# A change to a kernel

A Trainium2 kernel in raw Bass. Each change is traced through the code before it is run; then its result is given, and at the end why.

## The inputs

From the reference program:

~~~python
D_MODEL = 1024
BATCH = 1
SEQ = 512
DEPTH = 1
D_INNER = 2 * D_MODEL
D_ATTN = D_INNER // 2
D_SSM = D_INNER - D_ATTN
SB_HEAD_DIM = 64
SB_HEADS = D_ATTN // SB_HEAD_DIM
SSM_HEAD_DIM = 64
SSM_HEADS = D_SSM // SSM_HEAD_DIM
SSM_GROUPS = 2
SSM_STATE = 128
CONV_WIDTH = 4
SSD_CHUNK = 128
Q_BLOCK = 128
NORM_EPS = 1e-6
D_XBC = D_SSM + 2 * SSM_GROUPS * SSM_STATE
D_PROJ = 4 * D_ATTN + D_XBC + SSM_HEADS + D_SSM
DT_MIN = 1e-3
DT_MAX = 1e-1
DEPTH_2 = 2
ROPE_THETA = 500000.0
D_FF = 4 * D_MODEL
N_EVEN = (DEPTH_2 + 1) // 2
N_ODD = DEPTH_2 // 2
A_HEADS = 8
A_HEAD_DIM = 64
A_WIDTH = A_HEADS * A_HEAD_DIM
A_ROT_DIM = A_HEAD_DIM // 4
IDX_HEADS = 16
IDX_DIM = 64
TOPK_MAX = 256
B_GROUPS = 8
B_GROUP_DIM = 64
B_WIDTH = B_GROUPS * B_GROUP_DIM
CONV_WIDTH_2 = 3
EVEN_COLS = (A_WIDTH, A_WIDTH, A_WIDTH,
             IDX_HEADS * IDX_DIM, IDX_DIM, IDX_HEADS,
             B_WIDTH, B_WIDTH, B_WIDTH)
EVEN_IN_WIDTH = sum(EVEN_COLS)
EVEN_OUT_WIDTH = A_WIDTH + B_WIDTH
def setup_inputs(seed=0):
    out = dict(first_inputs(seed))
    for name, value in second_inputs(seed + 1).items():
        if name != "x":
            out[name + "_2"] = value
    return out
def setup_inputs(seed=0):
    import zlib
    import numpy as np
    out = dict(_drawn_inputs(seed))
    spreads = {}
    factors = {'conv_b': 4.149,
     'norm_mix_post_2': 3.173,
     'norm_ffn_pre_2': 3.345,
     'norm_ffn_post_2': 3.465,
     'odd_q_norm_2': 8.0,
     'odd_kv_norm_2': 4.819}
    for name, (base, spread) in spreads.items():
        noise = np.random.default_rng([zlib.crc32(name.encode()), seed]).standard_normal(out[name].shape)
        drawn = base * np.exp(spread * noise) if base else spread * noise
        out[name] = jnp.asarray(drawn.astype(out[name].dtype))
    for name, factor in factors.items():
        out[name] = (out[name] * factor).astype(out[name].dtype)
    return out
~~~

## The kernel

This version passes the check below. Parts that the changes do not touch are left out, as marked.

~~~python
import math
from contextlib import ExitStack
import concourse.bass as bass
from concourse import mybir
F32 = mybir.dt.float32
F32R = mybir.dt.float32r
I32 = mybir.dt.int32
ACT = mybir.ActivationFunctionType
ALU = mybir.AluOpType
AX = mybir.AxisListType.X
P = 128
SEQ = 512
DM = 1024
TT = SEQ // P
KT = DM // P
UNIT = 2048
# ... lines 17 to 20 left out
H1 = 16
HD = 64
GROUPS = 2
HG = H1 // GROUPS
XBC_T = 12
# ... lines 26 to 28 left out
C_QK = 96
# ... lines 30 to 39 left out
IDX_AT = {1: 0, 2: 256, 3: 640}
def phase_table():
    def rounds(n):
# ... lines 43 to 51 stand in the diff
    ]
    unit, free, full, table = 0, [0] * 4, [0] * 4, {}
    for name, units, (f, g) in rows:
        table[name] = (unit, list(free), list(full), units)
        unit += units
        free = [a + b for a, b in zip(free, f)]
        full = [a + b for a, b in zip(full, g)]
# ... lines 59 to 70 left out
def build_program(nc, x, c, w_ada, b_ada, norm_in_gain, w_in, conv_w, conv_b, dt_bias, a_log, d_skip,
# ... lines 72 to 75 left out
    PH = phase_table()
# ... lines 77 to 79 left out
    def S(name):
        if name not in sems:
            sems[name] = ctx.enter_context(nc.semaphore(name))
        return sems[name]
    cursor = [(nc.sbuf_base + 63) // 64 * 64]
    def at(name, shape, dtype=F32, offset=None):
        size = 4
        for n in shape[1:]:
            size *= n
        if offset is None:
            offset = cursor[0]
            cursor[0] += (size + 31) // 32 * 32
        return nc.alloc_sbuf_tensor_at(name, shape, dtype, offset=offset)
    wraw = [at(f"wraw{s}", [P, UNIT]) for s in range(2)]
    whi = [at(f"whi{s}", [P, UNIT], F32R) for s in range(2)]
    wlo = [at(f"wlo{s}", [P, UNIT], F32R) for s in range(2)]
    hhi = at("hhi", [P, KT, SEQ], F32R)
    hlo = at("hlo", [P, KT, SEQ], F32R)
    xres = at("xres", [P, TT, DM])
    ident = at("ident", [P, P])
# ... lines 100 to 103 left out
    neg_ge = at("neg_ge", [P, P], F32R)
    neg_one = at("neg_one", [P, P], F32R)
    mask_t = at("mask_t", [P, P], F32R)
    mask_q = at("mask_q", [P, P], F32R)
# ... lines 108 to 113 stand in the diff
    stat = at("stat", [P, 16, TT])
    rstd = at("rstd", [P, 16, TT])
    stat0 = at("stat0", [P, 16, TT])
    eps = at("eps", [P, 1])
    cact = at("cact", [P, KT])
    small = at("small", [P, 64])
    cosq = at("cosq", [P, TT, 8])
    sinq = at("sinq", [P, TT, 8])
# ... lines 122 to 128 left out
        return at(name, shape, dtype, offset=A0 + int(kb * KB))
# ... lines 130 to 146 left out
    vo = arena("vo", [P, TT, DM], 32)
# ... lines 148 to 151 left out
    za = arena("za", [P, TT, DM], 16)
    mix = arena("mix", [P, TT, DM], 16)
    xbc = arena("xbc", [P, XBC_T, SEQ + 3], 68)
    dts = arena("dts", [P, 6, TT * H1], 92.5)
    conv_acc = arena("conv_acc", [P, 2, SEQ], 94)
    zs = xres
    yt = arena("yt", [P, TT, DM], 0)
# ... lines 159 to 161 left out
    b_tm = arena("b_tm", [P, TT, 2 * P], 60)
# ... lines 163 to 167 left out
    qi_tm = arena("qi_tm", [P, TT, DM], 0)
    qk_tm = arena("qk_tm", [P, TT, DM], 16)
    kiw = arena("kiw", [P, TT, 144], 32)
# ... lines 171 to 177 left out
    rt = arena("rt", [P, 4, TT * H1 * 8], 94)
# ... lines 179 to 206 left out
    PDT = ctx.enter_context(nc.psum_tensor("PDT", [P, 4, SEQ], F32))
    PM = ctx.enter_context(nc.psum_tensor("PM", [P, 4, SEQ], F32))
    PD = [PDT[:, b, :] for b in range(4)]
    PX = [PM, PDT]
    C_C, C_CW, C_CB, C_SBG, C_SSG, C_MIX, C_FFN = 0, 8, 56, 68, 76, 84, 100
# ... lines 212 to 222 left out
    w_even_v, w_eo_v = kmajor(even_w_in_2[0]), kmajor(even_w_out_2[0])
# ... lines 224 to 227 left out
    def wview(t, kn, n):
        return t[:, 0:kn * n].rearrange("p (k n) -> p k n", k=kn)
# ... lines 230 to 239 left out
    def phase_done(eng, name):
        names = list(PH)
        after = PH[names[names.index(name) + 1]][1]
        for b in range(4):
            if after[b] > PH[name][1][b]:
                eng.wait_ge(S(f"bank_free{b}"), after[b])
    def full_wait(eng, name, b, r, unit):
        if b < 3:
            eng.wait_ge(S(f"bank_full{b}"), r + (PH[name][2][b] + 1))
        else:
# ... lines 250 to 257 stand in the diff
                  ("C", 1), ("C", 2), ("C", 3)]
    block = ctx.enter_context(nc.Block())
    @block.sync
    def _(sp):
        def load(dst, src, sem="params"):
            sp.dma_start(dst, src).then_inc(S(sem), 16)
        def unit(u, par, kn, n, src):
            if not isinstance(u, int) or u >= 2:
                sp.wait_ge(S("w_split"), u - 1)
            sp.dma_start(wview(wraw[par], kn, n), src).then_inc(S(f"w_loaded{par}"), 16)
        def columns(name, w, n_chunks, c0, k0=0):
            u0 = PH[name][0]
            def body(i):
                cc = c0 + i * 512 if isinstance(i, int) else sp.snap(i * 512 + c0)
                for h in range(2):
                    par = (u0 + h) % 2
                    unit(i * 2 + (u0 + h), par, 4, 512,
                         w[:, k0 + 4 * h:k0 + 4 * h + 4, bass.ds(cc, 512)])
            loop(sp, n_chunks, body)
# ... lines 277 to 328 left out
        u0 = PH["dt"][0]
        unit(u0, u0 % 2, 8, 16, w_in_v[:, :, 4 * DM + 1536:4 * DM + 1552])
        columns("z_attn", w_in_v, 2, 3 * DM)
        columns("wout_a", w_out_v, 2, 0)
        columns("wout_s", w_out_v, 2, 0, k0=8)
# ... lines 334 to 342 stand in the diff
        columns("v2", w_even_v, 1, DM)
        columns("gates", w_even_v, 3, 2640)
        sp.wait_ge(S("first_out"), TT)
# ... lines 346 to 354 left out
        u0 = PH["dq"][0]
        for h in range(2):
            unit(u0 + h, (u0 + h) % 2, 4, Q_RANK, w_dq_v[:, 4 * h:4 * h + 4, :])
        u0 = PH["dkv"][0]
        for h in range(2):
            unit(u0 + h, (u0 + h) % 2, 4, 288, w_dkv_v[:, 4 * h:4 * h + 4, :])
        u0 = PH["uq"][0]
        for n in range(3):
            unit(u0 + n, (u0 + n) % 2, 3, 512, w_uq_v[:, :, 512 * n:512 * n + 512])
        u0 = PH["ukv"][0]
# ... lines 365 to 367 left out
        sp.wait_ge(S("tr_read"), TR["lat"][0])
# ... lines 369 to 377 left out
    def _(pe):
        mm = nc.tensor.matmul
        def bank_wait(name, b, r):
            pe.wait_ge(S(f"bank_free{b}"), r + PH[name][1][b])
        def unit_wait(u):
            pe.wait_ge(S("w_split"), u + 1)
        def tm(bank, n, act, k0, ws, kn, nn, c0, start, stop, t):
            hi, lo = act
            wh, wl = wview(whi[ws], kn, nn), wview(wlo[ws], kn, nn)
            for k in range(kn):
                sth, stl = hi[:, k0 + k, t * P:t * P + P], lo[:, k0 + k, t * P:t * P + P]
                mm(bank, sth, wh[:, k, c0:c0 + n], start=start and k == 0, stop=False)
                mm(bank, sth, wl[:, k, c0:c0 + n], start=False, stop=False)
                last = mm(bank, stl, wh[:, k, c0:c0 + n], start=False, stop=stop and k == kn - 1)
            return last
        def fm(bank, act, k0, ws, f, start, stop):
            hi, lo = act
            wh, wl = wview(whi[ws], 4, 512), wview(wlo[ws], 4, 512)
# ... lines 396 to 401 left out
        def full(last, b):
            last.then_inc(S("w_used" if b == 3 else f"bank_full{b}"), 1)
        def two_units(name, first, r, i, stride, feature_major, n=512):
            u0 = PH[name][0] + first
            for h in range(2):
                unit_wait(i * stride + (u0 + h))
                for b in range(4):
                    if h == 0:
                        bank_wait(name, b, r)
                    if feature_major:
                        last = fm(PD[b], (hhi, hlo), 4 * h, (u0 + h) % 2, b, h == 0, h == 1)
                    else:
                        last = tm(PD[b][:, 0:n], n, (hhi, hlo), 4 * h, (u0 + h) % 2, 4, n, 0, h == 0, h == 1, b)
                    if h == 1:
                        full(last, b)
                if h == 0:
# ... lines 418 to 425 stand in the diff
                    last = nc.tensor.transpose(PM[:, k % 4, t * P:t * P + P], src(t, k), ident[:, :])
                last.then_inc(S("tr_done"), 1)
        def tile_transposes(name):
            for n in range(2 * TT):
                t, q = n // 2, n % 2
                pe.wait_ge(S(f"{name}_made"), t + 1)
                pe.wait_ge(S("tr_read"), max(TR[name][0], TR[name][0] + n - 3))
# ... lines 433 to 436 left out
        def transposed(name, nk):
            pe.wait_ge(S("tr_read"), TR[name][0] + nk)
        def mlp(name, layer):
# ... lines 440 to 442 left out
            def down(par, first, r, i, m):
                pe.wait_ge(S("hidden_ready"), m * 4 + (32 * layer + 4))
                for h in range(2):
                    unit_wait(i * 8 + (u0 + first + h))
                    for b in range(4):
                        bank_wait(name, b, r + h)
# ... lines 449 to 463 left out
        def ada(name, j, first, chi, clo):
            for h in range(2):
# ... lines 466 to 469 left out
                wh, wl = wview(whi[u % 2], 4, 512), wview(wlo[u % 2], 4, 512)
# ... lines 471 to 490 left out
        def sb_scores(h):
            p0, ft = HD * (h % 2), h // 2
            for n, blocks in enumerate(SB_CHUNKS):
                if h:
                    pe.wait_ge(S("sb_weights"), 3 * (h - 1) + n + 1)
# ... lines 496 to 502 left out
        def sb_tails(h):
            for n, blocks in enumerate(SB_CHUNKS):
# ... lines 505 to 516 left out
                last.then_inc(S("sb_tail"), 1)
        def sb_values(h):
            if h >= 2:
                pe.wait_ge(S("sb_out"), h - 1)
            pe.wait_ge(S("sb_weights"), 3 * h + 3)
            for t in range(TT):
                for s in range(t + 1):
                    cj, cc = SB_AT[s]
                    a = SB_FIRST[cj] + cc + (t - s) * P
                    last = mm(PM[:, 3, (h % 2) * 256 + t * HD:(h % 2) * 256 + t * HD + HD], sb_w[:, a:a + P],
                              vo[:, s, h * HD:h * HD + HD], start=s == 0, stop=s == t)
# ... lines 528 to 544 stand in the diff
                last = tm(PD[b], 512, (hhi, hlo), 4 * h, u % 2, 4, 512, 0, h == 0, h == 1, b)
            if h == 1:
                full(last, b)
            elif b == 3:
                last.then_inc(S("w_used"), 1)
        for h in range(H1):
            sb_scores(h)
            if h:
                sb_values(h - 1)
            piece(*SB_PIECES[3 * h])
# ... lines 555 to 567 stand in the diff
        mm(PM[:, 3, 128:192], ones[:, :], dts[:, 1, :], start=True, stop=True).then_inc(S("scan_cum"), 1)
        for g in range(GROUPS):
            for t in range(TT):
# ... lines 571 to 580 stand in the diff
            pe.wait_ge(S("ldm_made"), t + 1)
            if n:
                pe.wait_ge(S("scan_dec"), n)
            for h in range(HG):
# ... lines 585 to 590 stand in the diff
            first, *rest = step_pieces(n)
            piece(*first)
            if t:
# ... lines 594 to 617 left out
        for p in SCAN_PIECES[3 * TT:]:
            piece(*p)
        pe.wait_ge(S("y_ssm_made"), TT)
        transposes("y_ssm", 8, lambda t, k: yt[:, t, k * P:k * P + P])
        transposed("y_ssm", 8)
# ... lines 623 to 634 stand in the diff
        transposed("ki", 1)
        for h in range(H1):
            p0 = HD * (h % 2)
            for t in range(1, TT):
                if h:
                    pe.wait_ge(S("idx_relu"), 3 * (h - 1) + t)
                mm(PM[:, t - 1, 0:(t + 1) * P], qit[p0:p0 + HD, h // 2, t * P:t * P + P],
                   kit[p0:p0 + HD, 0:(t + 1) * P], start=True, stop=True).then_inc(S("idx_dots"), 1)
# ... lines 643 to 645 left out
        pe.wait_ge(S("qk_roped"), 1)
# ... lines 647 to 709 left out
        u0 = PH["uq"][0]
# ... lines 711 to 715 left out
        u0 = PH["ukv"][0]
# ... lines 717 to 728 left out
        def turn_qk(h, m):
            pe.wait_ge(S("tr_read"), TR["heads"][0] + 2 * h + m)
            for t in range(TT):
                src = k_tm[:, t, h, :] if m else q_tm[:, t, h * C_QK:h * C_QK + C_QK]
# ... lines 733 to 759 left out
    def _(act):
        def hi(i, base, stride):
            if isinstance(i, int) and i * stride + base >= PH["end"][0]:
                return
            act.wait_ge(S(f"w_loaded{base % 2}"), i * (8 * stride) + 16 * (base // 2 + 1))
            if base >= 2:
                act.wait_ge(S("w_used"), i * stride + (base - 1))
            nc.scalar.activation(whi[base % 2][:, :], wraw[base % 2][:, :], ACT.Copy).then_inc(S("w_hi"), 1)
        def rounds(name, n, dst=None, func=ACT.Copy, scale=1.0, unrolled=False):
            u0 = PH[name][0]
            def body(i):
                hi(i, u0 + 1, 2)
                hi(i, u0 + 2, 2)
                for b in range(4):
                    if dst is not None:
                        full_wait(act, name, b, i, i * 2 + (u0 + 1))
                        nc.scalar.activation(dst(i, b), PD[b], func, scale=scale).then_inc(S(f"bank_free{b}"), 1)
            if unrolled:
                for i in range(n):
                    body(i)
            else:
                loop(act, n, body)
        def split_tiles(name, nk, gain, k0, after):
            act.wait_ge(S("w_used"), PH[after][0])
            for k in range(nk):
# ... lines 785 to 794 stand in the diff
            n = n_squares[0]
            if n >= 2:
                act.wait_ge(S("squares"), n - 1)
            nc.scalar.activation(junk[:, n % 2, 0:src.shape[1]], src, ACT.Square, accum_out=total)\
                .then_inc(S("squares"), 1)
            n_squares[0] += 1
        def inverse_rms(s, t, src, d=DM, first_half=False):
# ... lines 802 to 809 left out
        def half_square(s, t, src):
            square(src, stat0[:, s, t:t + 1])
            act.wait_ge(S("squares"), n_squares[0])
# ... lines 813 to 822 stand in the diff
                else:
                    if t == 0:
                        act.wait_ge(S("w_used"), PH[after][0])
                    for q in range(2):
                        n = 2 * t + q
                        act.wait_ge(S("tr_done"), TR[name][0] + n + 1)
                        nc.scalar.activation(hhi[:, 4 * q:4 * q + 4, t * P:t * P + P],
                                             PM[:, n % 4, :].rearrange("p (k c) -> p k c", k=4), ACT.Copy)\
                            .then_inc(S("tr_hi"), 1)
        def output_layer(name, s, m):
# ... lines 833 to 835 left out
            for b in range(4):
                full_wait(act, name, b, 0, u0 + 1)
                half_square(s, b, PD[b])
                nc.scalar.activation(m[:, b, 0:512], PD[b], ACT.Copy).then_inc(S(f"bank_free{b}"), 1)
            hi(0, u0 + 3, 0)
            hi(0, u0 + 4, 0)
        def second_half(name):
            def result(t):
                full_wait(act, name, t, 1, PH[name][0] + 3)
                return PD[t]
            return result
        def mlp(name, layer):
            u0 = PH[name][0]
            def up(first, r, i, m):
# ... lines 850 to 852 left out
                def relu(b):
                    full_wait(act, name, b, r, i * 8 + (u0 + first + 1))
# ... lines 855 to 884 left out
        def mlp_sums(name, s):
            for h in range(2):
                def result(t):
# ... lines 888 to 915 left out
        def sb_head(h):
# ... lines 917 to 922 left out
            if h:
                act.wait_ge(S("sb_tail"), 3 * h)
            for n in range(3):
                a = slice(SB_FIRST[n], SB_FIRST[n] + SB_WIDE[n])
                act.wait_ge(S("sb_softplus"), 3 * h + n + 1)
                nc.scalar.activation(sb_hi[:, a], sb_l[:, a], ACT.Copy).then_inc(S("sb_high"), 1)
# ... lines 929 to 932 left out
            for n in range(3):
                a = slice(SB_FIRST[n], SB_FIRST[n] + SB_WIDE[n])
                act.wait_ge(S("sb_tail"), 3 * h + n + 1)
                nc.scalar.activation(sb_w[:, a], PM[:, n, 0:SB_WIDE[n]], ACT.Exp).then_inc(S("sb_weights"), 1)
            after_piece(*SB_PIECES[3 * h + 2])
        def after_piece(name, r, h, b):
# ... lines 939 to 941 left out
            if h == 1 and name != "z_attn":
                full_wait(act, name, b, r, u)
                if name == "xbc":
                    dst = xbc[:, 4 * r + b, 3:SEQ + 3]
                else:
                    dst = (zs if name == "z_ssm" else mix)[:, b, 512 * r:512 * r + 512]
                nc.scalar.activation(dst, PD[b], ACT.Copy).then_inc(S(f"bank_free{b}"), 1)
        hi(0, PH["xbc"][0] + 1, 0)
        nc.scalar.preload_act_table_set("natural_log_exp_and_others")
        for h in range(H1):
            sb_head(h)
        act.wait_ge(S("dt_clamped"), 1)
        nc.scalar.activation(dts[:, 0, :], dts[:, 0, :], ACT.Exp).then_inc(S("dt_exp"), 1)
# ... lines 955 to 991 stand in the diff
                act.wait_ge(S("scan_diag"), n - 1)
            nc.scalar.activation(dec[n % 2][:, :, :].rearrange("p h l -> p (h l)"),
                                 PM[:, 0:2, :].rearrange("p a b -> p (a b)"), ACT.Exp).then_inc(S("scan_dec"), 1)
# ... lines 995 to 1004 left out
        u0 = PH["wout_s"][0]
# ... lines 1006 to 1009 left out
                    act.wait_ge(S("x2_made"), t + 1)
                    half_square(3, t, xres[:, t, 0:512])
# ... lines 1012 to 1020 stand in the diff
            if h >= 2:
                act.wait_ge(S("idx_sum"), 3 * (h - 1))
# ... lines 1023 to 1028 left out
        act.wait_ge(S("idx_sum"), 3 * H1)
        rounds("gates", 3, lambda i, b: [gb[:, b, :], gc[:, b, 2:SEQ + 2], xi[:, b, :]][i], unrolled=True)
        copy_tiles("qk", 8, lambda k: qkt[:, k, :], lambda k: HD ** -0.5 if k < 4 else 1.0)
        act.wait_ge(S("w_used"), PH["wo2"][0])
        for f in range(4):
            act.wait_ge(S("conv2_out"), f + 1)
            nc.scalar.activation(hhi[:, 4 + f, :], ca[:, f, :], ACT.Copy).then_inc(S("conv2_hi"), 1)
# ... lines 1036 to 1045 left out
        def turned(n, pt):
# ... lines 1047 to 1049 left out
            nc.scalar.activation(pt[n % 2][:, 0:SEQ], PX[n % 2][:, 0, :], ACT.Copy).then_inc(S("att_pt"), 1)
# ... lines 1051 to 1060 left out
        for name, dst, n in (("dq", cq, Q_RANK), ("dkv", kva, KV_RANK + 32)):
# ... lines 1062 to 1074 left out
        u0 = PH["uq"][0]
# ... lines 1076 to 1081 left out
        u0 = PH["ukv"][0]
# ... lines 1083 to 1104 left out
    def _(pool):
        g = nc.gpsimd
        def lo(i, base, stride):
            if base >= PH["end"][0]:
                return
            pool.wait_ge(S("w_hi"), i * stride + (base + 1))
            g.tensor_tensor(wlo[base % 2][:, :], wraw[base % 2][:, :], fl(whi[base % 2][:, :]), ALU.subtract)\
                .then_inc(S("w_split"), 1)
# ... lines 1113 to 1155 left out
        g.memset(xbc[:, :, 0:3], 0.0).then_inc(S("pads"), 1)
        pairs("xbc", 3)
        pairs("z_ssm", 2)
        lo(0, PH["dt"][0] + 1, 0)
# ... lines 1160 to 1167 stand in the diff
                            fill=DROPPED, base=0, pattern=[[-1, P]], channel_multiplier=1)\
                .then_inc(S("score_masked"), 1)
        pairs("qk2", 2)
# ... lines 1171 to 1191 left out
    def _(dve):
        v = nc.vector
        chained = [0]
        def link(ins):
            chained[0] += 1
            ins.then_inc(S("dve_chain"), 1)
            dve.wait_ge(S("dve_chain"), chained[0])
        def split_tiles(name, nk, gain, k0):
            for k in range(nk):
                dve.wait_ge(S("tr_hi"), TR[name][1] + k + 1)
                v.scalar_tensor_tensor(out=hlo[:, k0 + k, :], in0=PM[:, k % 4, :], scalar=gain(k),
                                       in1=fl(hhi[:, k0 + k, :]), op0=ALU.mult, op1=ALU.subtract)\
                    .then_inc(S("tr_read"), 1)
        def norm_tiles(s, order, first, onto_x, name, row_wait):
            dve.wait_ge(S("row_pre"), row_wait)
            for step, t in order:
                if step == "first":
                    first(t)
                elif step == "A":
                    dve.wait_ge(S(f"rms{s}"), t + 1)
                    onto_x(t)
                elif step == "B":
                    dve.wait_ge(S(f"rms{s + 1}"), t + 1)
                    v.scalar_tensor_tensor(out=xn[:, t, :], in0=xres[:, t, :], scalar=rstd[:, s + 1, t:t + 1],
                                           in1=row_c[:, :], op0=ALU.mult, op1=ALU.mult)\
                        .then_inc(S(f"{name}_made"), 1)
                else:
                    for q in range(2):
                        n = 2 * t + q
                        dve.wait_ge(S("tr_hi"), TR[name][1] + n + 1)
# ... lines 1222 to 1228 stand in the diff
            sb = s[:, :, :].unsqueeze(2).to_broadcast(shape)
            x1, x2 = view[:, :, :, 0:half], view[:, :, :, half:2 * half]
            t = [tmp[:, j, 0:n].rearrange("p (a h d) -> p a h d", a=TT, h=heads) for j in range(4)]
            v.tensor_tensor(t[0], x1, cb, ALU.mult)
            v.tensor_tensor(t[1], x2, sb, ALU.mult)
# ... lines 1234 to 1240 stand in the diff
        dve.wait_ge(S("tr_done"), 2)
        v.tensor_copy(col_a[:, 0:ROWS_A], PM[:, 2, 0:ROWS_A])
        v.tensor_copy(col_b[:, 0:ROWS_B], PM[:, 2, P:P + ROWS_B]).then_inc(S("tr_read"), 1)
# ... lines 1244 to 1254 left out
        for j, c0 in enumerate((DM, DM + 512, 0, 512)):
            full_unit = PH["ada_ss"][0] + 2 * j + 2
            dve.wait_ge(S("w_used"), full_unit)
            v.tensor_tensor(mod[:, c0:c0 + 512], PD[j], b_row[:, c0:c0 + 512], ALU.add).then_inc(S(f"bank_free{j}"), 1)
            if j < 2:
                dve.wait_ge(S(f"bank_free{j}"), 1)
# ... lines 1261 to 1272 left out
        for t in range(TT):
            dve.wait_ge(S("h_scaled"), t + 1)
            v.tensor_tensor(xn[:, t, :], xn[:, t, :], mod[:, 0:DM], ALU.add).then_inc(S("h_made"), 1)
        for j in range(2):
            dve.wait_ge(S("w_used"), PH["ada_g"][0] + 2 * j + 2)
            v.tensor_tensor(gate[:, 512 * j:512 * j + 512], PD[j], row_b[:, 512 * j:512 * j + 512], ALU.add)\
                .then_inc(S(f"bank_free{j}"), 1)
        split_tiles("h", 8, lambda k: 1.0, 0)
        def sb_emit(h):
            dve.wait_ge(S("sb_pv"), h + 1)
            v.tensor_copy(vo[:, :, h * HD:h * HD + HD],
# ... lines 1284 to 1295 stand in the diff
            dve.wait_ge(S(f"bank_free{ct % 4}"), PH["xbc"][1][ct % 4] + ct // 4 + 1)
            if ct == 0:
                dve.wait_ge(S("pads"), 1)
            if ct >= 2:
                dve.wait_ge(S("conv_sum"), ct - 1)
            col = [col_a[:, C_CW + 12 * j + ct:C_CW + 12 * j + ct + 1] for j in range(4)]
            link(v.tensor_scalar(acc, xbc[:, ct, 0:SEQ], col[0], col_a[:, C_CB + ct:C_CB + ct + 1], ALU.mult, ALU.add))
            for j in range(1, 3):
                link(v.scalar_tensor_tensor(out=acc, in0=xbc[:, ct, j:j + SEQ], scalar=col[j], in1=acc,
# ... lines 1305 to 1311 stand in the diff
                dve.wait_ge(S("sb_z"), 3 * h + n + 1)
                if h:
                    dve.wait_ge(S("sb_split"), 3 * (h - 1) + n + 1)
# ... lines 1315 to 1321 stand in the diff
                dve.wait_ge(S("sb_ln"), 3 * h + n + 1)
                v.tensor_tensor(sb_l[:, a], PM[:, n, 0:SB_WIDE[n]], sb_l[:, a], ALU.max).then_inc(S("sb_softplus"), 1)
            for n in range(3):
# ... lines 1325 to 1333 stand in the diff
                               in0=dts[:, 0, :].rearrange("p (t h) -> p t h", t=TT), scalar=-1.0,
                               in1=small[:, 16:32].unsqueeze(1).to_broadcast(rows4), op0=ALU.mult, op1=ALU.mult)\
            .then_inc(S("ld_made"), 1)
        dve.wait_ge(S("rms1"), TT)
        dve.wait_ge(S("scan_cb"), 1)
        for g in range(GROUPS):
# ... lines 1340 to 1349 stand in the diff
        def heads(ap):
            return ap.rearrange("p (h d) -> p h d", d=HD)
# ... lines 1352 to 1356 left out
        split_tiles("y_attn", 8, lambda k: col_a[:, C_SBG + k:C_SBG + k + 1], 0)
        dve.wait_ge(S("cbm_made"), 1)
        dve.wait_ge(S("scan_exps"), 1)
        dve.wait_ge(S("zs_silu"), TT)
        for t in range(TT):
# ... lines 1362 to 1370 left out
            for g in range(GROUPS):
                n = 2 * t + g
                cols = slice(g * 512, g * 512 + 512)
# ... lines 1374 to 1407 left out
        def add_mix(b, i):
            full_wait(dve, "wout_s", b, i, PH["wout_s"][0] + 2 * i + 1)
            cols = slice(512 * i, 512 * i + 512)
            m = mix[:, b, cols]
            v.tensor_tensor(m, PD[b], m, ALU.add).then_inc(S(f"bank_free{b}"), 1)
            dve.wait_ge(S(f"bank_free{b}"), PH["wout_s"][1][b] + i + 1)
            link(v.tensor_tensor(m, m, gate[:, cols], ALU.mult))
            v.tensor_tensor(xres[:, b, cols], xres[:, b, cols], m, ALU.add).then_inc(S("x2_made"), 1)
        for b in range(4):
            add_mix(b, 0)
        def last_norm(t):
            v.scalar_tensor_tensor(out=xres[:, t, :], in0=xres[:, t, :], scalar=rstd[:, 3, t:t + 1], in1=row_a[:, :],
                                   op0=ALU.mult, op1=ALU.mult).then_inc(S("first_out"), 1)
# ... lines 1421 to 1423 left out
        norm_tiles(3, order, lambda t: add_mix(t, 1), last_norm, "mix0", 16)
        def post_norm(s, m, row, sem, psum=None):
            def step(t):
# ... lines 1427 to 1429 left out
                else:
                    dve.wait_ge(S(f"bank_free{t}"), PH[psum][1][t] + 1)
                    for h, src in enumerate((m[:, t, 0:512], PD[t])):
# ... lines 1433 to 1435 left out
                        if h == 0:
                            link(op)
                        else:
                            op.then_inc(S(f"bank_free{t}"), 1)
# ... lines 1440 to 1455 stand in the diff
                r = relu_s[:, h % 2, IDX_AT[t]:IDX_AT[t] + (t + 1) * P]
                sc = score[:, t, 0:(t + 1) * P]
                w = kiw[:, t, 128 + h:129 + h]
# ... lines 1459 to 1475 left out
        for t in range(1, TT):
            dve.wait_ge(S("top_taken"), 3 * (TOPK // 8 - 1) + t)
# ... lines 1478 to 1485 stand in the diff
        link(v.tensor_tensor(gc[:, :, 2:SEQ + 2], gc[:, :, 2:SEQ + 2], xi[:, :, :], ALU.mult))
        for f in range(4):
# ... lines 1488 to 1509 left out
        def emit(n, d, dst):
# ... lines 1511 to 1514 left out
            v.tensor_tensor(dst, PM[:, 3, 256 * s:256 * s + 256].rearrange("p (t d) -> p t d", t=TT),
                            d[:, s, :].unsqueeze(2).to_broadcast([P, TT, HD]), ALU.mult).then_inc(S("att_out"), 1)
# ... lines 1517 to 1577 left out
        u0 = PH["ukv"][0]
# ... lines 1579 to 1596 left out
            v.tensor_copy(kth[h % 2][0:C_QK, :], PDT[0:C_QK, 3, :]).then_inc(S("tr_read"), 1)
# ... lines 1598 to 1612 left out
        last = post_norm(13, mixm, row_a, "post_ffn1")
# ... lines 1614 to 1636 left out
~~~

## The check

Each version is built for the chip and then run in the instruction-level simulator with its race detector on. The run must end, and the outputs must be finite and agree with the reference within bounds. A version can fail by a data race, a semaphore race, a deadlock, NaN or inf, wrong values, a read of memory that it has not written, or a refusal by the build. The simulator fills memory that was never written with NaN and refuses most reads of bytes that still belong to an earlier tile.

## Change 1, to the kernel above

~~~diff
--- before.py
+++ after.py
@@ -43,9 +43,9 @@
         return [n] * 4, [n, n, n, 0]
     rows = [
         ("ada_ss", 8, ([1] * 4, [0] * 4)), ("ada_g", 4, ([1, 1, 0, 0], [0] * 4)), ("q", 4, rounds(2)), ("k", 4, rounds(2)), ("v", 4, rounds(2)),
-        ("xbc", 6, rounds(3)), ("z_ssm", 4, rounds(2)), ("dt", 1, ([1, 0, 0, 0], [0] * 4)),
+        ("xbc", 6, rounds(3)), ("z_ssm", 4, rounds(2)), ("dt", 1, ([0, 0, 0, 2], [0] * 4)),
         ("z_attn", 4, rounds(2)), ("wout_a", 4, rounds(2)),
-        ("wout_s", 4, rounds(2)), ("qi", 4, rounds(2)), ("kiw", 1, rounds(1)), ("qk2", 4, rounds(2)),
+        ("wout_s", 4, rounds(2)), ("kiw", 1, ([0, 0, 0, 1], [0] * 4)), ("qi", 4, rounds(2)), ("qk2", 4, rounds(2)),
         ("v2", 2, rounds(1)), ("gates", 6, rounds(3)), ("wo2", 4, rounds(2)), ("mlp0", 32, rounds(24)),
         ("dq", 2, rounds(1)), ("dkv", 2, rounds(1)), ("uq", 3, rounds(3)),
         ("ukv", 2, ([4] * 4, [4, 4, 4, 2])), ("wo3", 4, rounds(2)), ("mlp1", 32, rounds(24)),
@@ -108,6 +108,7 @@
     scratch = at("scratch", [P, P])
     scratch1 = at("scratch1", [P, P])
     junk = at("junk", [P, 2, DM], mybir.dt.bfloat16)
+    tall = at("tall", [P, SEQ], offset=cursor[0] - 4 * DM)
     sinall = at("sinall", [P, TT, 24])
     col_a = at("col_a", [P, P])
     col_b = at("col_b", [P, 32])
@@ -250,8 +251,10 @@
             eng.wait_ge(S("w_used"), unit + 1)
     def pieces(name, rounds):
         return [(name, r, h, b) for r in range(rounds) for h in range(2) for b in range(4)]
-    SB_PIECES = pieces("xbc", 3) + pieces("z_ssm", 2) + [("dt", 0, 0, 0)] + pieces("z_attn", 1)
+    SB_PIECES = pieces("xbc", 3) + pieces("z_ssm", 2) + [("dt", 0, 0, 3)] + pieces("z_attn", 1)
     SCAN_PIECES = pieces("wout_a", 2)
+    dt_head = SB_PIECES.index(("dt", 0, 0, 3)) // 3
+    assert SB_PIECES.index(("dt", 0, 0, 3)) % 3 < 2
     def step_pieces(n):
         return SCAN_PIECES[(3 * n + 1) // 2:(3 * n + 4) // 2]
     NORM_ORDER = [("A", 0), ("A", 1), ("B", 0), ("A", 2), ("B", 1), ("A", 3), ("B", 2), ("C", 0), ("B", 3),
@@ -334,9 +337,9 @@
         sp.wait_ge(S("y_gated"), TT)
         load(xres[:, :, :], x[0].rearrange("(t p) n -> p t n", p=P), "x_again")
         load(row_c[:, :], norm_mix_pre_2[0].partition_broadcast(P), "row_pre")
-        columns("qi", w_even_v, 2, 1536)
         u0 = PH["kiw"][0]
         unit(u0, u0 % 2, 8, 80, w_even_v[:, :, 2560:2640])
+        columns("qi", w_even_v, 2, 1536)
         phase_done(sp, "ada_g")
         load(row_b[:, :], norm_mix_post_2[0].partition_broadcast(P), "row_mix0")
         columns("qk2", w_even_v, 2, 0)
@@ -418,8 +421,8 @@
                     last.then_inc(S("w_used"), 1)
         def chunks(name, n, feature_major):
             loop(pe, n, lambda i: two_units(name, 0, i, i, 2, feature_major))
-        def transposes(name, nk, src):
-            for k in range(nk):
+        def transposes(name, nk, src, first=0):
+            for k in range(first, nk):
                 n = TR[name][0] + k
                 pe.wait_ge(S("tr_read"), max(TR[name][0], n - 3))
                 for t in range(TT):
@@ -528,17 +531,30 @@
             last.then_inc(S("sb_pv"), 1)
         for name in ("q", "k", "v"):
             phase_done(pe, name)
+        def narrow(name, n):
+            u = PH[name][0]
+            unit_wait(u)
+            bank_wait(name, 3, 0)
+            wh, wl = wview(whi[u % 2], KT, n), wview(wlo[u % 2], KT, n)
+            for k in range(KT):
+                mm(PD[3][0:n, :], wh[:, k, :], hhi[:, k, :], start=k == 0, stop=False)
+                mm(PD[3][0:n, :], wh[:, k, :], hlo[:, k, :], start=False, stop=False)
+                last = mm(PD[3][0:n, :], wl[:, k, :], hhi[:, k, :], start=False, stop=k == KT - 1)
+            last.then_inc(S("w_used"), 1)
+        def turn_narrow(name, n, bank):
+            pe.wait_ge(S("bank_free3"), PH[name][1][3] + 1)
+            for t in range(TT):
+                last = nc.tensor.transpose(bank[:, n * t:n * t + n], tall[0:n, t * P:t * P + P], ident[0:n, 0:n])
+            last.then_inc(S(f"{name}_turned"), 1)
         def piece(name, r, h, b):
             u = PH[name][0] + 2 * r + h
+            if name == "dt":
+                narrow("dt", H1)
+                return
             if b == 0:
                 unit_wait(u)
             if h == 0:
                 bank_wait(name, b, r)
-            if name == "dt":
-                for t in range(TT):
-                    last = tm(PD[0][:, 16 * t:16 * t + 16], 16, (hhi, hlo), 0, u % 2, 8, 16, 0, True, True, t)
-                last.then_inc(S("w_used"), 1)
-                return
             if name == "xbc":
                 last = fm(PD[b], (hhi, hlo), 4 * h, u % 2, b, h == 0, h == 1)
             else:
@@ -555,13 +571,22 @@
             piece(*SB_PIECES[3 * h + 1])
             sb_tails(h)
             piece(*SB_PIECES[3 * h + 2])
+            if h == dt_head:
+                turn_narrow("dt", H1, PD[3])
         sb_values(H1 - 1)
         for p in SB_PIECES[3 * H1:]:
             piece(*p)
-        two_units("z_attn", 2, 1, 0, 2, False)
-        pe.wait_ge(S("conv_done"), XBC_T)
-        transposes("scan", 10, lambda t, k: xbc[:, k, t * P:t * P + P])
+        pe.wait_ge(S("conv_sum"), XBC_T)
+        pe.wait_ge(S("sb_weights"), 3 * H1)
+        pe.wait_ge(S("sb_out"), H1)
+        for n, p in enumerate(pieces("z_attn", 2)[8:]):
+            piece(*p)
+            first = n + min(n, 2)
+            if n == 6:
+                pe.wait_ge(S("conv_done"), 2)
+            transposes("scan", first + (2 if n < 2 else 1), lambda t, k: xbc[:, k, t * P:t * P + P], first)
         transposed("scan", 10)
+        pe.wait_ge(S("conv_done"), 4)
         pe.wait_ge(S("ld_made"), 1)
         mm(PM[:, 3, 0:64], tri_le[:, :], dts[:, 1, :], start=True, stop=True)
         mm(PM[:, 3, 64:128], tri_gt[:, :], dts[:, 1, :], start=True, stop=True)
@@ -571,10 +596,10 @@
                 last = mm(PM[:, g, t * P:t * P + P], xbc[:, 8 + g, t * P:t * P + P], xbc[:, 10 + g, t * P:t * P + P],
                           start=True, stop=True)
         last.then_inc(S("scan_cb"), 1)
-        pe.wait_ge(S("scan_exps"), 1)
-        pe.wait_ge(S("cbm_made"), 1)
-        pe.wait_ge(S("y_attn_made"), TT)
-        transposes("y_attn", 8, lambda t, k: vo[:, t, k * P:k * P + P])
+        pe.wait_ge(S("cum_read"), 1)
+        for half in range(2):
+            pe.wait_ge(S("y_attn_made"), TT * (half + 1))
+            transposes("y_attn", 4 * half + 4, lambda t, k: vo[:, t, k * P:k * P + P], 4 * half)
         transposed("y_attn", 8)
         def segment(n):
             t, g = n // 2, n % 2
@@ -585,6 +610,7 @@
                 last = mm(PM[:, h // 4, (h % 4) * P:(h % 4) * P + P], ldm[:, g * HG + h, :], tri_le[:, :],
                           start=True, stop=True)
             last.then_inc(S("scan_seg"), 1)
+        pe.wait_ge(S("scan_exps"), 1)
         segment(0)
         for n in range(2 * TT):
             t, g = n // 2, n % 2
@@ -623,12 +649,10 @@
         chunks("wout_s", 2, False)
         tile_transposes("mix0")
         transposed("mix0", 8)
-        chunks("qi", 2, False)
-        u0 = PH["kiw"][0]
-        unit_wait(u0)
-        for t in range(TT):
-            bank_wait("kiw", t, 0)
-            full(tm(PD[t][:, 0:80], 80, (hhi, hlo), 0, u0 % 2, 8, 80, 0, True, True, t), t)
+        narrow("kiw", 80)
+        two_units("qi", 0, 0, 0, 2, False)
+        turn_narrow("kiw", 80, PM[:, 0, :])
+        two_units("qi", 2, 1, 0, 2, False)
         pe.wait_ge(S("qi_roped"), 1)
         transposes("qi", 8, lambda t, k: qi_tm[:, t, k * P:k * P + P])
         transposes("ki", 1, lambda t, k: kiw[:, t, 0:P])
@@ -785,10 +809,11 @@
                 act.wait_ge(S("tr_done"), TR[name][0] + k + 1)
                 nc.scalar.activation(hhi[:, k0 + k, :], PM[:, k % 4, :], ACT.Copy, scale=gain(k))\
                     .then_inc(S("tr_hi"), 1)
-        def copy_tiles(name, nk, dst, scale=lambda k: 1.0):
-            for k in range(nk):
+        def copy_tiles(name, nk, dst, scale=lambda k: 1.0, func=ACT.Copy, first=0):
+            for k in range(first, nk):
                 act.wait_ge(S("tr_done"), TR[name][0] + k + 1)
-                nc.scalar.activation(dst(k), PM[:, k % 4, :], ACT.Copy, scale=scale(k)).then_inc(S("tr_read"), 1)
+                nc.scalar.activation(dst(k), PM[:, k % 4, :], func, scale=scale(k))\
+                    .then_inc(S("tr_read"), 1)
         n_squares = [0]
         n_logs = [0]
         def square(src, total):
@@ -813,10 +838,12 @@
             nc.scalar.activation(stat0[:, s, t:t + 1], stat0[:, s, t:t + 1], ACT.Identity, scale=1.0 / DM,
                                  bias=eps[:, :]).then_inc(S("logs"), 1)
             n_logs[0] += 1
-        def norm_tiles(s, result, x_ready, name, after):
+        def norm_tiles(s, result, x_ready, name, after, early=None):
             for step, t in NORM_ORDER:
                 if step == "A":
                     inverse_rms(s, t, result(t), first_half=True)
+                    if t == TT - 1 and early is not None:
+                        hi(0, early, 0)
                 elif step == "B":
                     act.wait_ge(S(x_ready), t + 1)
                     inverse_rms(s + 1, t, xres[:, t, :])
@@ -955,37 +982,36 @@
         nc.scalar.activation(small[:, 16:32], small[:, 16:32], ACT.Exp).then_inc(S("dt_exp"), 1)
         act.wait_ge(S("dt_exp"), 2)
         nc.scalar.activation(dts[:, 0, :], dts[:, 0, :], ACT.Ln, bias=1.0).then_inc(S("dt_ln"), 1)
-        act.wait_ge(S("sb_tail"), 3 * H1)
-        def gate_round(i):
-            for b in range(4):
-                full_wait(act, "z_attn", b, i, PH["z_attn"][0] + 2 * i + 1)
-                nc.scalar.activation(za[:, b, 512 * i:512 * i + 512], PD[b], ACT.Copy).then_inc(S(f"bank_free{b}"), 1)
-        def scan_inputs(first, end):
-            for ct in range(first, end):
-                act.wait_ge(S("conv_sum"), ct + 1)
-                nc.scalar.activation(xbc[:, ct, 0:SEQ], xbc[:, ct, 0:SEQ], ACT.Silu).then_inc(S("conv_done"), 1)
-        gate_round(0)
-        hi(0, PH["z_attn"][0] + 3, 0)
+        u0 = PH["z_attn"][0]
+        hi(0, u0 + 3, 0)
         act.wait_ge(S("sb_out"), H1)
         for t in range(TT):
             inverse_rms(1, t, vo[:, t, :])
-        scan_inputs(0, 8)
-        hi(0, PH["wout_a"][0], 0)
-        scan_inputs(8, XBC_T)
+        for ct in range(8, XBC_T):
+            if ct == 8:
+                act.wait_ge(S("conv_sum"), XBC_T)
+            nc.scalar.activation(xbc[:, ct, 0:SEQ], xbc[:, ct, 0:SEQ], ACT.Silu).then_inc(S("conv_done"), 1)
+        def turned_scan(first, end):
+            copy_tiles("scan", min(end, 8), lambda k: yt[:, :, k * P:k * P + P], func=ACT.Silu, first=first)
+            copy_tiles("scan", end, lambda k: b_tm[:, :, (k - 8) * P:(k - 7) * P], first=max(first, 8))
+        turned_scan(0, 6)
+        hi(0, u0 + 4, 0)
+        for t in range(TT):
+            act.wait_ge(S(f"bank_free{t}"), PH["z_attn"][1][t] + 1)
+            nc.scalar.activation(za[:, t, 0:512], za[:, t, 0:512], ACT.Silu).then_inc(S("za_silu"), 1)
+        turned_scan(6, 10)
+        for t in range(TT):
+            full_wait(act, "z_attn", t, 1, u0 + 3)
+            nc.scalar.activation(za[:, t, 512:DM], PD[t], ACT.Silu).then_inc(S(f"bank_free{t}"), 1)
+        hi(0, u0 + 5, 0)
+        split_tiles("y_attn", 8, lambda k: col_a[:, C_SBG + k:C_SBG + k + 1], 0, "wout_a")
         phase_done(act, "z_ssm")
         for t in range(TT):
             nc.scalar.activation(zs[:, t, :], zs[:, t, :], ACT.Silu).then_inc(S("zs_silu"), 1)
-        gate_round(1)
-        hi(0, PH["wout_a"][0] + 1, 0)
-        phase_done(act, "z_attn")
-        for t in range(TT):
-            nc.scalar.activation(za[:, t, :], za[:, t, :], ACT.Silu).then_inc(S("za_silu"), 1)
-        copy_tiles("scan", 10, lambda k: yt[:, :, k * P:k * P + P] if k < 8 else b_tm[:, :, (k - 8) * P:(k - 7) * P])
         nc.scalar.preload_act_table_set("natural_log_exp_and_others")
-        act.wait_ge(S("scan_cum"), 1)
-        nc.scalar.activation(dts[:, 2:5, :], PM[:, 3, 0:192].rearrange("p (a b) -> p a b", a=3), ACT.Exp)\
+        act.wait_ge(S("cum_read"), 1)
+        nc.scalar.activation(dts[:, 2:5, :], dts[:, 2:5, :], ACT.Exp)\
             .then_inc(S("scan_exps"), 1)
-        split_tiles("y_attn", 8, lambda k: col_a[:, C_SBG + k:C_SBG + k + 1], 0, "wout_a")
         for n in range(2 * TT):
             act.wait_ge(S("scan_seg"), n + 1)
             if n >= 2:
@@ -1012,9 +1038,8 @@
         def second_sum(t):
             act.wait_ge(S("x2_made"), TT + t + 1)
             return xres[:, t, 512:DM]
-        norm_tiles(3, second_sum, "first_out", "mix0", "qi")
+        norm_tiles(3, second_sum, "first_out", "mix0", "kiw", early=PH["kiw"][0] + 1)
         rounds("qi", 2, lambda i, b: qi_tm[:, b, bass.ds(i * 512, 512)])
-        hi(0, PH["kiw"][0] + 1, 0)
         copy_tiles("qi", 8, lambda k: qit[:, k, :])
         copy_tiles("ki", 1, lambda k: kit[:, :])
         for h in range(H1):
@@ -1160,8 +1185,8 @@
         pairs("z_attn", 2)
         pairs("wout_a", 2)
         pairs("wout_s", 2)
+        lo(0, PH["kiw"][0] + 1, 0)
         pairs("qi", 2)
-        lo(0, PH["kiw"][0] + 1, 0)
         for t in range(1, TT):
             pool.wait_ge(S("idx_sum"), 3 * H1)
             g.affine_select(out=score[:, t, t * P:t * P + P], in_=score[:, t, t * P:t * P + P], compare_op=ALU.is_ge,
@@ -1222,7 +1247,7 @@
                         tile_lo = (slice(None), slice(4 * q, 4 * q + 4), slice(t * P, t * P + P))
                         v.tensor_tensor(hlo[tile_lo], PM[:, n % 4, :].rearrange("p (k c) -> p k c", k=4),
                                         fl(hhi[tile_lo]), ALU.subtract).then_inc(S("tr_read"), 1)
-        def rope(view, heads, half, c, s, tmp):
+        def rope(view, heads, half, c, s, tmp, sem=None):
             n = TT * heads * half
             shape = [P, TT, heads, half]
             cb = c[:, :, :].unsqueeze(2).to_broadcast(shape)
@@ -1234,7 +1259,11 @@
             v.tensor_tensor(t[2], x2, cb, ALU.mult)
             link(v.tensor_tensor(t[3], x1, sb, ALU.mult))
             v.tensor_tensor(x1, t[0], t[1], ALU.subtract)
-            link(v.tensor_tensor(x2, t[2], t[3], ALU.add))
+            op = v.tensor_tensor(x2, t[2], t[3], ALU.add)
+            if sem is None:
+                link(op)
+            else:
+                op.then_inc(sem, 1)
         dve.wait_ge(S("c_hi"), 1)
         v.tensor_tensor(clo[:, :, :], cact[:, :].unsqueeze(2).to_broadcast([P, KT, P]), fl(chi[:, :, :]),
                         ALU.subtract).then_inc(S("c_split"), 1)
@@ -1284,12 +1313,15 @@
                           PM[:, 3, (h % 2) * 256:(h % 2) * 256 + 256].rearrange("p (t d) -> p t d", t=TT))\
                 .then_inc(S("sb_out"), 1)
         rows4 = [P, TT, H1]
+        def narrow_out(name, n):
+            dve.wait_ge(S("w_used"), PH[name][0] + 1)
+            v.tensor_copy(tall[0:n, :], PD[3][0:n, :]).then_inc(S("bank_free3"), 1)
         def dt_raw():
-            dve.wait_ge(S("w_used"), PH["dt"][0] + 1)
+            dve.wait_ge(S("dt_turned"), 1)
             v.tensor_tensor(dts[:, 5, :].rearrange("p (t h) -> p t h", t=TT),
-                            PD[0][:, 0:64].rearrange("p (t h) -> p t h", t=TT),
-                            small[:, 0:16].unsqueeze(1).to_broadcast(rows4), ALU.add).then_inc(S("bank_free0"), 1)
-            dve.wait_ge(S("bank_free0"), PH["z_attn"][1][0])
+                            PD[3][:, 0:64].rearrange("p (t h) -> p t h", t=TT),
+                            small[:, 0:16].unsqueeze(1).to_broadcast(rows4), ALU.add).then_inc(S("bank_free3"), 1)
+            dve.wait_ge(S("bank_free3"), PH["z_attn"][1][3])
             v.tensor_scalar(dts[:, 0, :], dts[:, 5, :], CLAMP, None, ALU.min).then_inc(S("dt_clamped"), 1)
         def convolution(ct):
             acc = conv_acc[:, ct % 2, :]
@@ -1305,7 +1337,6 @@
                                             op0=ALU.mult, op1=ALU.add))
             v.scalar_tensor_tensor(out=xbc[:, ct, 0:SEQ], in0=xbc[:, ct, 3:3 + SEQ], scalar=col[3], in1=acc,
                                    op0=ALU.mult, op1=ALU.add).then_inc(S("conv_sum"), 1)
-        dt_at = SB_PIECES.index(("dt", 0, 0, 0))
         for h in range(H1):
             for n in range(3):
                 a = slice(SB_FIRST[n], SB_FIRST[n] + SB_WIDE[n])
@@ -1315,7 +1346,7 @@
                 v.tensor_scalar(sb_l[:, a], PM[:, n, 0:SB_WIDE[n]], CLAMP, None, ALU.min).then_inc(S("sb_clamped"), 1)
             if h:
                 sb_emit(h - 1)
-            if h == dt_at // 3:
+            if h == dt_head + 1:
                 dt_raw()
             for n in range(3):
                 a = slice(SB_FIRST[n], SB_FIRST[n] + SB_WIDE[n])
@@ -1325,9 +1356,14 @@
                 a = slice(SB_FIRST[n], SB_FIRST[n] + SB_WIDE[n])
                 dve.wait_ge(S("sb_high"), 3 * h + n + 1)
                 v.tensor_tensor(sb_lo[:, a], sb_l[:, a], fl(sb_hi[:, a]), ALU.subtract).then_inc(S("sb_split"), 1)
+            if h == dt_head:
+                narrow_out("dt", H1)
             if 3 <= h < 3 + XBC_T:
                 convolution(h - 3)
         sb_emit(H1 - 1)
+        for b in range(TT):
+            full_wait(dve, "z_attn", b, 0, PH["z_attn"][0] + 1)
+            v.tensor_copy(za[:, b, 0:512], PD[b]).then_inc(S(f"bank_free{b}"), 1)
         dve.wait_ge(S("dt_ln"), 1)
         link(v.tensor_tensor(dts[:, 0, :], dts[:, 5, :], dts[:, 0, :], ALU.max))
         v.scalar_tensor_tensor(out=dts[:, 1, :].rearrange("p (t h) -> p t h", t=TT),
@@ -1340,10 +1376,17 @@
             op = v.tensor_tensor(cbm[:, 4 * g:4 * g + 4, :], PM[:, g, :].rearrange("p (t l) -> p t l", t=TT),
                                  tri_le[:, :].unsqueeze(1).to_broadcast([P, TT, P]), ALU.mult)
         op.then_inc(S("cbm_made"), 1)
-        for t in range(TT):
-            dve.wait_ge(S("za_silu"), t + 1)
-            v.scalar_tensor_tensor(out=vo[:, t, :], in0=vo[:, t, :], scalar=rstd[:, 1, t:t + 1], in1=za[:, t, :],
-                                   op0=ALU.mult, op1=ALU.mult).then_inc(S("y_attn_made"), 1)
+        dve.wait_ge(S("scan_cum"), 1)
+        v.tensor_copy(dts[:, 2:5, :], PM[:, 3, 0:192].rearrange("p (a b) -> p a b", a=3)).then_inc(S("cum_read"), 1)
+        for half in range(2):
+            for t in range(TT):
+                if half:
+                    dve.wait_ge(S(f"bank_free{t}"), PH["z_attn"][1][t] + 2)
+                else:
+                    dve.wait_ge(S("za_silu"), t + 1)
+                cols = slice(512 * half, 512 * half + 512)
+                v.scalar_tensor_tensor(out=vo[:, t, cols], in0=vo[:, t, cols], scalar=rstd[:, 1, t:t + 1],
+                                       in1=za[:, t, cols], op0=ALU.mult, op1=ALU.mult).then_inc(S("y_attn_made"), 1)
         def per_head(row, t, g, n=HG):
             a = t * H1 + g * HG
             return dts[:, row, a:a + n].unsqueeze(2).to_broadcast([P, n, HD])
@@ -1440,16 +1483,15 @@
                     dve.wait_ge(S(f"bank_free{t}"), PH[psum][1][t] + 2)
                 v.tensor_tensor(xres[:, t, :], xres[:, t, :], m[:, t, :], ALU.add).then_inc(S(sem), 1)
             return step
-        for t in range(TT):
-            full_wait(dve, "kiw", t, 0, PH["kiw"][0])
-            v.tensor_copy(kiw[:, t, 0:64], PD[t][:, 0:64])
-            v.tensor_scalar(kiw[:, t, 128:144], PD[t][:, 64:80], H1 ** -0.5 * HD ** -0.5, None, ALU.mult)\
-                .then_inc(S(f"bank_free{t}"), 1)
+        narrow_out("kiw", 80)
+        dve.wait_ge(S("kiw_turned"), 1)
+        turned_kiw = PM[:, 0, 0:80 * TT].rearrange("p (t n) -> p t n", t=TT)
+        v.tensor_copy(kiw[:, :, 0:64], turned_kiw[:, :, 0:64])
+        link(v.tensor_scalar(kiw[:, :, 128:144], turned_kiw[:, :, 64:80], H1 ** -0.5 * HD ** -0.5, None, ALU.mult))
+        rope(kiw[:, :, 0:64].rearrange("p t (h d) -> p t h d", d=HD), 1, 8, cosq, sinq, rt)
+        link(v.tensor_copy(kiw[:, :, 64:128], kiw[:, :, 0:64]))
         phase_done(dve, "qi")
-        phase_done(dve, "kiw")
-        rope(qi_tm[:, :, :].rearrange("p t (h d) -> p t h d", d=HD), H1, 8, cosq, sinq, rt)
-        rope(kiw[:, :, 0:64].rearrange("p t (h d) -> p t h d", d=HD), 1, 8, cosq, sinq, rt)
-        v.tensor_copy(kiw[:, :, 64:128], kiw[:, :, 0:64]).then_inc(S("qi_roped"), 1)
+        rope(qi_tm[:, :, :].rearrange("p t (h d) -> p t h d", d=HD), H1, 8, cosq, sinq, rt, S("qi_roped"))
         for h in range(H1):
             for t in range(1, TT):
                 dve.wait_ge(S("idx_relu"), 3 * h + t)
@@ -1478,8 +1520,7 @@
             v.tensor_scalar(bias_q[:, t, 0:(t + 1) * P], score[:, t, 0:(t + 1) * P], CHOSEN, NEG, ALU.not_equal,
                             ALU.mult).then_inc(S("bias_made"), 1)
         phase_done(dve, "qk2")
-        rope(qk_tm[:, :, :].rearrange("p t (h d) -> p t h d", d=HD), H1, 8, cosq, sinq, rt)
-        v.tensor_copy(kiw[:, :, 64:128], kiw[:, :, 0:64]).then_inc(S("qk_roped"), 1)
+        rope(qk_tm[:, :, :].rearrange("p t (h d) -> p t h d", d=HD), H1, 8, cosq, sinq, rt, S("qk_roped"))
         phase_done(dve, "gates")
         dve.wait_ge(S("pads"), 2)
         dve.wait_ge(S("tr_read"), TR["qk"][0] + 8)
~~~

### Trace

1. Hunks in order.
- Table: `dt` frees bank 3 twice and no other. `kiw` (bank 3, one free, no full) moves ahead of `qi`.
- `tall` is placed at `cursor[0] - 4 * DM`.
- The dt piece gets bank 3; `dt_head` and an assertion are new.
- SP loads kiw's unit before qi's.
- `transposes` gains `first`.
- `narrow` and `turn_narrow` are new on PE, using PD[3], `tall` and the `*_turned` semaphores.
- PE mixes z_attn round 1 with the scan transposes; y_attn turns in halves behind `cum_read`; `scan_exps` moves to `segment(0)`.
- PE's kiw/qi tail is rewritten.
- ACT: `copy_tiles` gains func and first, `norm_tiles` gains `early`, and the scan prologue is reordered.
- Pool: kiw's `lo` moves.
- DVE: `rope` gains a semaphore; `narrow_out`, `dt_raw`, the za copies, the cum copy, the split y_attn products and the kiw code change.

2. Does `tall` overlap `junk`? `at` counts 4 bytes per element, so junk reserves 4·2·1024 = 8192 bytes, while bf16 data fills only the first 4096. `tall` starts at +4096 and takes 2048 bytes. It is disjoint from junk and from `sinall`.

3. dt's position: xbc gives 24 pieces and z_ssm 16, so dt is index 40, `dt_head` = 13, remainder 1; the assertion holds. In head 13 PE runs scores, values(12), piece 39 (z_ssm b3), narrow, tails, piece 41, turn. Narrow's `bank_wait(name, 3, 0)` needs ACT's evacuation of piece 39. ACT's calls for 3h and 3h+1 are left out. `after_piece` is called in piece order, and the call for piece 40 must already precede the tails-dependent `sb_weights`, if it stands where the omitted lines 929-932 allow. This is not fully printed.

4. `narrow` operands: stationary `wh[:, k, :]` is [128,16], moving `hhi[:, k, :]` is [128,512], output PD[3][0:16,:], exactly one 2 KiB bank. All are F32R inputs and an F32 PSUM output. The products wh·hhi, wh·hlo and wl·hhi are the three used before. `start` holds only at k=0, and the last product at k=7 stops. For kiw M=80, within 128.

5. dt handshake, with base F = `PH["dt"][1][3]`. DVE head 13: `narrow_out` waits w_used dt+1, copies to tall, bank_free3 = F+1. PE `turn_narrow` waits F+1 and puts four [128,16] blocks into PD[3][:,0:64]. DVE head 14: `dt_raw` waits `dt_turned` 1, reads, F+2. Its next wait is `PH["z_attn"][1][3]` = F+2. z_attn b3 is piece 44, after tails(14), which follow `dt_raw`; so no cycle. The columns 16t+h match `(t h)`.

6. ACT's hi for dt: does changing the tuple's b from 0 to 3 lose a split? Lines 939-941 are left out. The printed neighbours (`xbc+1` before the heads, `z_attn+3` after them) fit a split of u+2 after each unit's last piece, so b=3 suits such a rule. The lines themselves are unseen.

7. z_attn round 0: DVE copies PD[b] into `za[:, b, 0:512]` after `sb_emit(15)`, thus after sb_pv 16. PE's in-order matmuls, as the Trainium skill's TensorE page states, place head 15's tails before that, and sb_values had waited sb_weights 48. Old attention data in za's range has therefore been consumed. Bank 3 waits w_used z+2, given by piece 48, which PE issues before the loop.

8. The mixed loop: n=0 turns k 0,1; n=1 turns 2,3; n=2 turns 4; n=3 turns 5; n=4..7 turn 6,7,8,9. That is ten in total. k=4 waits one read, k=9 waits six. ACT's `turned_scan(0, 6)` supplies six; its second call is range(8,6), empty. Then hi(z+4) needs w_used z+3, given by n=3's piece. n=4 needs unit z+3 split, whose hi came first. At n=6 conv_done ≥ 2 covers xbc 8 and 9. No cycle forms: ACT's wait for the first-half banks depends only on DVE's copies, and `turned_scan(6, 10)` waits only for PE.

9. Are raw xbc 0..7 stable? PE waits conv_sum 12, and ACT now writes in place only ct 8..11. Silu lands in yt on the way out. The C.B products wait `conv_done` 4, which covers 10 and 11. A left-out line waiting for conv_done above 4 would hang; none is printed. PM was emptied: banks 0..2 by sb_weights 48 and bank 3 by sb_out 16.

10. The cum copy: dts[:, 2:5, :] is 192 values from PM[:,3,0:192], after scan_cum. `cum_read` follows the cbm reads on DVE's FIFO, so PE may overwrite PM for y_attn. ACT exponentiates in place after it. `scan_exps` now comes after ACT's zs silu and its side of the y_attn split; PE waits for it only before `segment(0)`, and ACT's path needs only y_attn transposes already issued. DVE makes both halves before its own split loop.

11. y_attn: half 0 waits `za_silu` t+1 and half 1 waits bank_free +2, the ACT Silu written straight into `za[:, t, 512:DM]`. Increments total eight. PE waits 4, turns k 0..3 (columns 0..511), then waits 8 and turns 4..7. k=4 needs a tr_read by DVE after half 1, which does not depend on PE's second batch. mix shares za's bytes, but PE passes y_attn_made 8 before wout_a pieces.

12. Unit chain at kiw: the final wout_s split is kiw (partly left out), `early` splits kiw+1 = qi with w_used ≥ kiw, and rounds qi splits qi+1..qi+4, the last being qk2's first. Pool gives `lo(kiw+1)`, then qi's pairs; SP loads the same order. ACT's `early` hi stands behind second_sum(3), which needs all of wout_s, so its w_used wait is satisfiable. No split is skipped or doubled.

13. kiw data: DVE waits w_used kiw+1 and fills tall[0:80]. Its previous reader finished before `dt_turned`. PE runs qi round 0; bank 3 needs DVE's free. Then it turns into PM[:,0,0:320], under 512 columns and drained by `transposed("mix0", 8)`. DVE reads [P,4,64] and [P,4,16] with matching shapes, links, ropes, links. qi_roped comes later in DVE order, so PE's next PM 0 write follows those reads. Tables cosq/sinq are made in left-out lines; whether they precede this earlier rope is unseen.

14. `rope` with a semaphore: the last add increments instead of linking. The skipped link changes no count, since `chained` counts only issued links. rt is reused for qi only after the kiw rope's link and the linked copy. qk_roped drops a repeated copy of unchanged kiw bytes.

15. Weighing: no fault is found in printed lines. The riskiest new access is the PM transposes started between z_attn pieces; `pe.wait_ge(S("sb_weights"), 3 * H1)` with `sb_out` closes it. The remaining risk lies in the unseen `after_piece` body, the scan lines and any unseen `conv_done` wait. The forecast is that the version passes.

Verdict before the run: it passes the check (chance of passing: 82 in 100).

### Result

The version passed the check.

## Why change 1 passed

A near version deadlocked:

~~~text
DeadlockException: Deadlock detected!
simulate(): machine quiescent with 22 timeline(s) still parked — deadlock:
  core 0 I-10842: parked on SemWait { wait: SyncWait { sync_type: semaphore, id: 181, ant_name: Some("w_hi"), wait_mode: sem_ge_reg, wait_value: None, wait_reg: Some("Pool_tmp_10839") }, receive_overhead_ns: 35 }
  core 0 I-11692: parked on SemWait { wait: SyncWait { sync_type: semaphore, id: 189, ant_name: Some("tr_hi"), wait_mode: sem_ge_imm, wait_value: Some(9), wait_reg: None }, receive_overhead_ns: 7 }
[cut]
~~~

From that version to this one:

~~~diff
--- before.py
+++ after.py
@@ -597,6 +597,5 @@
                           start=True, stop=True)
         last.then_inc(S("scan_cb"), 1)
-        pe.wait_ge(S("scan_exps"), 1)
-        pe.wait_ge(S("cbm_made"), 1)
+        pe.wait_ge(S("cum_read"), 1)
         for half in range(2):
             pe.wait_ge(S("y_attn_made"), TT * (half + 1))
@@ -612,4 +611,5 @@
                           start=True, stop=True)
             last.then_inc(S("scan_seg"), 1)
+        pe.wait_ge(S("scan_exps"), 1)
         segment(0)
         for n in range(2 * TT):
@@ -1010,6 +1010,6 @@
             nc.scalar.activation(zs[:, t, :], zs[:, t, :], ACT.Silu).then_inc(S("zs_silu"), 1)
         nc.scalar.preload_act_table_set("natural_log_exp_and_others")
-        act.wait_ge(S("scan_cum"), 1)
-        nc.scalar.activation(dts[:, 2:5, :], PM[:, 3, 0:192].rearrange("p (a b) -> p a b", a=3), ACT.Exp)\
+        act.wait_ge(S("cum_read"), 1)
+        nc.scalar.activation(dts[:, 2:5, :], dts[:, 2:5, :], ACT.Exp)\
             .then_inc(S("scan_exps"), 1)
         for n in range(2 * TT):
@@ -1377,4 +1377,6 @@
                                  tri_le[:, :].unsqueeze(1).to_broadcast([P, TT, P]), ALU.mult)
         op.then_inc(S("cbm_made"), 1)
+        dve.wait_ge(S("scan_cum"), 1)
+        v.tensor_copy(dts[:, 2:5, :], PM[:, 3, 0:192].rearrange("p (a b) -> p a b", a=3)).then_inc(S("cum_read"), 1)
         for half in range(2):
             for t in range(TT):
~~~

The easiest break is the loop between ACT and PE around `scan_exps`. ACT now runs `split_tiles("y_attn", ...)` before the `ACT.Exp` that increments `scan_exps`. That split waits for `tr_done` from the y_attn transposes. PE must therefore issue them without needing `scan_exps`.

The passing version has PE wait for `cum_read` there and puts `pe.wait_ge(S("scan_exps"), 1)` after the transposes, before `segment(0)`. The scan sums must still leave PM bank 3 before transpose k=3 overwrites it. DVE copies them into `dts[:, 2:5, :]` and increments `cum_read`, after its `cbm` reads of PM banks 0 and 1. ACT exponentiates the copy in place.

The near version kept PE's `scan_exps` wait before the transposes, so PE waited for ACT and ACT for PE. In its message, `tr_hi` at 9 fits DVE's wait for the first y_attn tile, likely after the eight "h" tiles. Pool's `w_hi` wait is a likely consequence of ACT having stopped. PE's and ACT's own parked lines are not among those printed.

The deciding rule comes from the code: each engine's waits stand in program order, and a cycle of them never ends.

On a chip. No chip run of this version is shown, and a pass in the simulator leaves that open.

The trace in hindsight. The forecast was right. Step 10 decided it: "PE waits for it only before `segment(0)`", and ACT needs only transposes already issued. Step 11 completes it, since DVE makes both product halves before PE's second batch needs `tr_read`. Step 15 instead ranks the scan transposes between z_attn pieces as riskiest; the near run points to the `scan_exps` order.

The recounts hold: piece 40 in head 13, z_attn bank 3 at pieces 44 and 48, ten scan transposes, 320 columns for kiw.

Steps 3, 6, 12 and 13 lean on left-out lines: the `after_piece` calls and body, the kiw split, and where `cosq` is made. The pass settles those doubts for the simulator only, as it does the unseen `conv_done` waits of step 9.

To carry over. When an engine's activation is moved behind a loop that waits for another engine's transposes, check that the other engine does not wait for that activation before issuing them. If the wait also guarded a PSUM bank, check that an earlier read now guards it.
